# A change to a kernel

A Trainium2 kernel in Tile. Each change is traced through the code before it is run; then its result is given, and at the end why.

## The inputs

From the reference program:

~~~python
D_MODEL = 1024
BATCH = 1
SEQ = 1024
DEPTH = 2
N_EVEN = (DEPTH + 1) // 2
N_ODD = DEPTH // 2
ALPHA = (2 * DEPTH) ** 0.25
BETA = (8 * DEPTH) ** -0.25
LN_EPS = 1e-5
SC_WIDTH = D_MODEL
SC_KERNEL = 3
SSM_INNER = D_MODEL
SSM_HEADDIM = 64
SSM_HEADS = SSM_INNER // SSM_HEADDIM
SSM_GROUPS = 2
SSM_STATE = 128
SSM_CONV = 4
SSM_CHUNK = 128
SSM_XBC = SSM_INNER + 2 * SSM_GROUPS * SSM_STATE
MIX0_IN = 3 * SC_WIDTH + SSM_INNER + SSM_XBC + SSM_HEADS
MIX0_OUT = SC_WIDTH + SSM_INNER
FOX_HEADS = 16
FOX_HEADDIM = D_MODEL // FOX_HEADS
FOX_WIDTH = FOX_HEADS * FOX_HEADDIM
FOX_IN = 3 * FOX_WIDTH + FOX_HEADS
FOX_BLOCK = 128
D_FF = 2816
FFN_KERNEL = 3
kernel_name = 'hybrid_sconv_ssd_fox_deepnorm'
~~~

The reference program's inputs, by name, type and shape:

~~~text
x: float32 [1, 1024, 1024]
sc_ssm_w_in: float32 [1, 1024, 5648]
sc_conv_w: float32 [1, 3, 1024]
ssm_conv_w: float32 [1, 4, 1536]
ssm_conv_b: float32 [1, 1536]
ssm_dt_bias: float32 [1, 16]
ssm_a_log: float32 [1, 16]
ssm_d: float32 [1, 16]
ssm_norm_g: float32 [1, 1024]
sc_ssm_w_out: float32 [1, 2048, 1024]
fox_w_in: float32 [1, 1024, 3088]
fox_b_f: float32 [1, 16]
fox_w_out: float32 [1, 1024, 1024]
ffn_w_up: float32 [2, 1024, 5632]
ffn_conv_w: float32 [2, 3, 5632]
ffn_conv_b: float32 [2, 5632]
ffn_w_down: float32 [2, 2816, 1024]
ln_mix_g: float32 [2, 1024]
ln_mix_b: float32 [2, 1024]
ln_ffn_g: float32 [2, 1024]
ln_ffn_b: float32 [2, 1024]
~~~

## The kernel

This version passes the check below.

~~~python
import math
from contextlib import ExitStack
import concourse.bass as bass
import concourse.tile as tile
from concourse import mybir
from concourse._compat import with_exitstack
from concourse.masks import make_identity
F32 = mybir.dt.float32
F32R = mybir.dt.float32r
AF = mybir.ActivationFunctionType
ALU = mybir.AluOpType
PSUM = bass.MemoryType.PSUM
DRAM = bass.MemoryType.DRAM
P = 128
L = 1024
D = 1024
NT = L // P
KD = D // P
NH = 16
DFF = 2816
NFF = DFF // P
ALPHA = 4.0 ** 0.25
EPS = 1e-5
GF = 2
GO = 2
MASKED = 1e38
LAG = 1
FILL = 44
class Net:
    def __init__(self, ctx, tc, io):
        self.ctx, self.tc, self.nc, self.io = ctx, tc, tc.nc, io
        pool = lambda name, **k: ctx.enter_context(tc.tile_pool(name=name, **k))
        self.const = pool("const", bufs=1)
        self.xp = pool("xT", bufs=1)
        self.wp = pool("w", bufs=1)
        self.ps = pool("ps", bufs=1, space=PSUM)
        self.mm_next = 0
        self.low_engine = self.nc.vector
        self.dr = pool("dr", bufs=1, space=DRAM)
        self.small = pool("small", bufs=4)
        self.consts()
    def mm_ps(self, among=(0, 1, 2)):
        n = among[self.mm_next % len(among)]
        self.mm_next += len(among) > 1
        return self.ps.tile([P, L], F32, tag=f"mm{n}", name="mm")
    def sm_ps(self):
        return self.ps.tile([P, 512], F32, tag="sm", name="sm", bufs=2)
    def consts(self):
        nc, c, io = self.nc, self.const, self.io
        self.ident = c.tile([P, P], F32, name="ident")
        make_identity(nc, self.ident)
        self.tri = c.tile([P, P], F32, name="tri")
        nc.gpsimd.memset(self.tri, 1.0)
        nc.gpsimd.affine_select(out=self.tri, in_=self.tri, compare_op=ALU.is_ge, fill=0.0,
                                base=0, pattern=[[1, P]], channel_multiplier=-1)
        self.ones = c.tile([P, P], F32, name="ones")
        nc.gpsimd.memset(self.ones, 1.0)
        self.nhalf = c.tile([P, 16], F32, name="nhalf")
        nc.gpsimd.memset(self.nhalf, -0.5)
    def params(self):
        nc, c, io = self.nc, self.const, self.io
        def load(name, shape, src):
            t = c.tile(shape, F32, name=name)
            nc.sync.dma_start(t, src)
            return t
        self.ffn_cw = load("ffn_cw", [P, 2, 44, 3], io["ffn_conv_w"])
        self.ffn_cb = load("ffn_cb", [P, 2, 44], io["ffn_conv_b"])
        self.sc_cw = load("sc_cw", [P, 8, 3], io["sc_conv_w"])
        self.ssm_cw = load("ssm_cw", [P, 12, 4], io["ssm_conv_w"])
        self.ssm_cb = load("ssm_cb", [P, 12], io["ssm_conv_b"])
        self.norm_g = load("norm_g", [P, 8], io["ssm_norm_g"])
        row = lambda a: a.broadcast_to([P, a.shape[-1]])
        self.dt_bias = load("dt_bias", [P, NH], row(io["ssm_dt_bias"]))
        self.a_log = load("a_log", [P, NH], row(io["ssm_a_log"]))
        self.d_skip = load("d_skip", [P, NH], row(io["ssm_d"]))
        self.b_f = load("b_f", [P, NH], row(io["fox_b_f"]))
    def split(self, high, low, src, engine=None):
        self.nc.scalar.copy(high, src)
        (engine or self.nc.vector).tensor_sub(low, src, high.bitcast(F32))
    def weight(self, src, pool=None, bufs=2):
        raw = self.wp.tile([P, D], F32, tag="wraw", name="wraw", bufs=2)
        self.nc.sync.dma_start(raw, src)
        pool = pool or self.wp
        h = pool.tile([P, D], F32R, tag="wh", name="wh", bufs=bufs)
        l = pool.tile([P, D], F32R, tag="wl", name="wl", bufs=bufs)
        self.split(h, l, raw, self.low_engine)
        return h, l
    def new_xT(self):
        self.xh = self.xp.tile([P, KD, L], F32R, tag="xh", name="xh")
        self.xl = self.xp.tile([P, KD, L], F32R, tag="xl", name="xl")
        self.fresh = 3
    def project_steps(self, srcs, among=(0, 1, 2), each=48):
        nc = self.nc
        ws = [src if isinstance(src, tuple) else self.weight(src) for src in srcs]
        ps = [self.mm_ps(among) for _ in srcs]
        steps = [(k, t, n, half) for k in range(KD) for t in range(len(srcs)) for n in range(3) for half in range(2)]
        if len(srcs) == 1 and (self.fresh > 0 or len(among) == 1):
            self.fresh -= 1
            steps.sort(key=lambda s: s[3])
        for i, (k, t, n, half) in enumerate(steps):
            h, l = ws[t]
            w, x = ((h, self.xh), (h, self.xl), (l, self.xh))[n]
            hs = slice(half * 512, half * 512 + 512)
            nc.tensor.matmul(ps[t][:, hs], lhsT=w[:, k * P:(k + 1) * P], rhs=x[:, k, hs],
                             start=(k == 0 and n == 0), stop=(k == KD - 1 and n == 2))
            if i % each == each - 1:
                yield
        return ps
    def project(self, *srcs):
        steps = self.project_steps(srcs)
        while True:
            try:
                next(steps)
            except StopIteration as stop:
                return stop.value if len(srcs) > 1 else stop.value[0]
    def conv(self, out, ps, w, bias=None):
        nc = self.nc
        K = w.shape[-1]
        if bias is None:
            nc.scalar.activation(out, ps, AF.Copy, scale=w[:, K - 1:K])
        else:
            nc.scalar.activation(out, ps, AF.Identity, scale=w[:, K - 1:K], bias=bias)
        for s in range(1, K):
            nc.vector.scalar_tensor_tensor(out=out[:, s:], in0=ps[:, :L - s], scalar=w[:, K - 1 - s:K - s],
                                           in1=out[:, s:], op0=ALU.mult, op1=ALU.add)
    def down(self, ys, ws, evac):
        nc = self.nc
        for i in range(NT):
            ts = slice(i * P, (i + 1) * P)
            ps = self.mm_ps()
            for j, ((yh, yl), (wh, wl)) in enumerate(zip(ys, ws)):
                for n, (y, w) in enumerate(((yh, wh), (yh, wl), (yl, wh))):
                    for half in range(2):
                        hs = slice(half * 512, half * 512 + 512)
                        nc.tensor.matmul(ps[:, hs], lhsT=y[:, ts], rhs=w[:, hs],
                                         start=(j == 0 and n == 0), stop=(j == len(ys) - 1 and n == 2))
            evac(i, ps)
    def log1p_exp_neg_abs(self, x, tmp):
        nc, V = self.nc, self.nc.vector
        e, d, z, p = tmp
        nc.scalar.activation(e, x, AF.Abs)
        nc.scalar.activation(e, e, AF.Exp, scale=-1.0)
        V.tensor_scalar_add(d, e, 2.0)
        V.reciprocal(d, d)
        V.tensor_mul(d, d, e)
        V.tensor_mul(z, d, d)
        V.tensor_scalar_mul(p, z, 1.0 / 17)
        for c in (15, 13, 11, 9, 7, 5, 3):
            V.scalar_tensor_tensor(out=p, in0=p, scalar=1.0 / c, in1=z, op0=ALU.add, op1=ALU.mult)
        V.scalar_tensor_tensor(out=p, in0=p, scalar=1.0, in1=d, op0=ALU.add, op1=ALU.mult)
        return p
    def inv_sqrt(self, out, var, n):
        v = self.small.tile([P, n], F32, tag="isq", name="isq")
        self.nc.vector.tensor_scalar_add(v, var, EPS)
        self.nc.gpsimd.tensor_tensor(out, v, self.nhalf[:, :n], op=ALU.pow)
    def thin_weight(self, src):
        nc = self.nc
        raw = self.wp.tile([P, KD, P], F32, tag="wraw", name="wraw", bufs=2)
        nc.gpsimd.memset(raw, 0.0)
        nc.sync.dma_start(raw[:, :, :NH], src)
        h = self.wp.tile([P, D], F32R, tag="wh", name="wh", bufs=2)
        l = self.wp.tile([P, D], F32R, tag="wl", name="wl", bufs=2)
        self.split(h, l, raw.rearrange("p k c -> p (k c)"))
        return h, l
    def token_major_16(self, ps, t):
        nc = self.nc
        nc.scalar.copy(t[:NH], ps[:NH])
        tp = self.sm_ps()
        for i in range(NT):
            nc.tensor.transpose(tp[:, i * NH:(i + 1) * NH], t[:NH, i * P:(i + 1) * P], self.ident[:NH, :NH])
        return tp
    def ln_params(self, pool, g, b):
        lg = pool.tile([P, D], F32, name="lng")
        lb = pool.tile([P, D], F32, name="lnb")
        self.nc.sync.dma_start(lg, g.broadcast_to([P, D]))
        self.nc.sync.dma_start(lb, b.broadcast_to([P, D]))
        return lg, lb
    def layer_norm(self, r, rsum, lg, lb, junk):
        nc, V = self.nc, self.nc.vector
        t = lambda name: self.small.tile([P, 1], F32, tag=name, name=name)
        nm, sq, rs = t("nm"), t("sq"), t("rs")
        V.tensor_scalar_mul(nm, rsum, -1.0 / D)
        nc.scalar.activation(junk, r, AF.Square, bias=nm, accum_out=sq)
        V.scalar_tensor_tensor(out=r, in0=r, scalar=nm, in1=lg, op0=ALU.add, op1=ALU.mult)
        V.tensor_scalar(sq, sq, 1.0 / D, EPS, op0=ALU.mult, op1=ALU.add)
        nc.gpsimd.tensor_tensor(rs, sq, self.nhalf[:, :1], op=ALU.pow)
        V.scalar_tensor_tensor(out=r, in0=r, scalar=rs, in1=lb, op0=ALU.mult, op1=ALU.add)
    def to_xT(self, i, r):
        nc = self.nc
        ts = slice(i * P, (i + 1) * P)
        for q in range(2):
            ps = self.sm_ps()
            for k in range(4):
                nc.tensor.transpose(ps[:, k * P:(k + 1) * P], r[:, (4 * q + k) * P:(4 * q + k + 1) * P], self.ident)
            ks = slice(4 * q, 4 * q + 4)
            self.split(self.xh[:, ks, ts], self.xl[:, ks, ts], ps.rearrange("p (k t) -> p k t", k=4))
    def ffn(self, layer, r, last):
        nc, tc, io = self.nc, self.tc, self.io
        xh, xl = self.xh, self.xl
        with tc.tile_pool(name=f"ffn{layer}", bufs=1) as fp:
            lg, lb = self.ln_params(fp, io["ln_ffn_g"][layer], io["ln_ffn_b"][layer])
            junk = fp.tile([P, D], F32, tag="ug", name="junk", bufs=4)
            rsum = self.small.tile([P, NT], F32, tag="rsum", name="rsum", bufs=1)
            def up(j):
                t = []
                for c in (j, NFF + j):
                    ps = self.project(io["ffn_w_up"][layer, c])
                    a = fp.tile([P, L], F32, tag="ug", name="ug", bufs=4)
                    self.conv(a, ps, self.ffn_cw[:, layer, c], self.ffn_cb[:, layer, c:c + 1])
                    t.append(a)
                u, g = t
                nc.scalar.activation(g, g, AF.Silu)
                nc.vector.tensor_mul(u, u, g)
                h = fp.tile([P, L], F32R, tag="hh", name="hh", bufs=GF + 2)
                l = fp.tile([P, L], F32R, tag="hl", name="hl", bufs=GF + 2)
                self.split(h, l, u)
                return h, l
            ys = []
            for g in range(0, NFF, GF):
                first, final = g == 0, g + GF == NFF
                while len(ys) < (NFF if g + 2 * GF >= NFF else g + GF + 1):
                    ys.append(up(len(ys)))
                ws = [self.weight(io["ffn_w_down"][layer, j], fp, GF + 1) for j in range(g, g + GF)]
                if final and not last:
                    self.new_xT()
                def evac(i, ps):
                    nc.vector.scalar_tensor_tensor(out=r[i], in0=r[i], scalar=ALPHA if first else 1.0, in1=ps,
                                                   op0=ALU.mult, op1=ALU.add,
                                                   **({"accum_out": rsum[:, i:i + 1]} if final else {}))
                    if final:
                        self.layer_norm(r[i], rsum[:, i:i + 1], lg, lb, junk)
                        if last:
                            nc.sync.dma_start(io["out"][i * P:(i + 1) * P, :], r[i])
                        else:
                            self.to_xT(i, r[i])
                self.down(ys[g:g + GF], ws, evac)
    def mixer0(self):
        nc, tc, io = self.nc, self.tc, self.io
        V = nc.vector
        win = io["sc_ssm_w_in"]
        self.new_xT()
        self.fresh = 0
        first = []
        for k in range(KD):
            if k < 2:
                first.append(self.weight(win[32 + k]))
            raw = self.rp.tile([P, L], F32, tag=f"r{k}", name="xraw")
            nc.sync.dma_start(raw, io["xT"][k])
            self.split(self.xh[:, k, :], self.xl[:, k, :], raw)
        ya_d = self.dr.tile([8, P, L], F32, name="ya_d")
        acs_d = self.dr.tile([P, P], F32, name="acs_d")
        u_d = self.dr.tile([8, P, L], F32, name="u_d")
        with ExitStack() as s1:
            cq = s1.enter_context(tc.tile_pool(name="cq", bufs=1))
            xs = [self.rp.tile([P, D], F32, tag=f"r{c}", name=f"xs{c}") for c in range(NT)]
            with ExitStack() as s2:
                sp = s2.enter_context(tc.tile_pool(name="ssd", bufs=1))
                started = self.project(*first)
                self.params()
                sm = lambda name: sp.tile([P, P], F32, name=name)
                chead = lambda a: a.rearrange("p (c h) -> p c h", h=NH)
                over_c = lambda a: a.unsqueeze(1).broadcast_to([P, NT, NH])
                dps = self.token_major_16(self.project(self.thin_weight(io["sc_ssm_w_dt"])), cq.tile([P, L], F32, tag="cv", name="t16", bufs=2))
                dtr, dt, dta = sm("dtr"), sm("dt"), sm("dta")
                V.tensor_add(chead(dtr), chead(dps[:, :P]), over_c(self.dt_bias))
                lp = self.log1p_exp_neg_abs(dtr, [sm(n) for n in ("e", "d", "z", "p")])
                V.tensor_scalar_max(dtr, dtr, 0.0)
                V.scalar_tensor_tensor(out=dt, in0=lp, scalar=2.0, in1=dtr, op0=ALU.mult, op1=ALU.add)
                ea = self.small.tile([P, NH], F32, tag="ea", name="ea", bufs=1)
                nc.scalar.activation(ea, self.a_log, AF.Exp)
                V.scalar_tensor_tensor(out=chead(dta), in0=chead(dt), scalar=-1.0, in1=over_c(ea),
                                       op0=ALU.mult, op1=ALU.mult)
                aps = self.sm_ps()
                nc.tensor.matmul(aps[:, :P], lhsT=self.tri, rhs=dta, start=True, stop=True)
                acs, eacs, cd, dtd = sm("acs"), sm("eacs"), sm("cd"), sm("dtd")
                V.tensor_copy(acs, aps[:, :P])
                nc.scalar.activation(eacs, aps[:, :P], AF.Exp)
                tps = self.sm_ps()
                nc.tensor.matmul(tps[:, :P], lhsT=self.ones, rhs=dta, start=True, stop=True)
                nc.scalar.activation(cd, tps[:, :P], AF.Exp)
                V.tensor_sub(dtd, tps[:, :P], acs)
                nc.scalar.activation(dtd, dtd, AF.Exp)
                V.tensor_mul(dtd, dtd, dt)
                rps = self.sm_ps()
                nc.tensor.transpose(rps[:, :P], acs, self.ident)
                acsT = sm("acsT")
                V.tensor_copy(acsT, rps[:, :P])
                nc.sync.dma_start(acs_d, acsT)
                bch, cch, btok = [], [], []
                for j in range(12):
                    ps = started[j] if j < 2 else self.project(win[32 + j])
                    if j < 8:
                        a = cq.tile([P, L], F32, tag="cv", name="cv", bufs=2)
                    else:
                        a = sp.tile([P, L], F32, name=f"bc{j}")
                        (bch if j < 10 else cch).append(a)
                    self.conv(a, ps, self.ssm_cw[:, j], self.ssm_cb[:, j:j + 1])
                    nc.scalar.activation(a, a, AF.Silu)
                    if j >= 10:
                        continue
                    if j >= 8:
                        b = sp.tile([P, L], F32, name=f"btok{j - 8}")
                        btok.append(b)
                    for q in range(2):
                        tp = self.sm_ps()
                        for c in range(4):
                            nc.tensor.transpose(tp[:, c * P:(c + 1) * P], a[:, (4 * q + c) * P:(4 * q + c + 1) * P], self.ident)
                        if j >= 8:
                            nc.scalar.copy(b[:, q * 512:q * 512 + 512], tp)
                        else:
                            for c in range(4):
                                nc.scalar.copy(xs[4 * q + c][:, j * P:(j + 1) * P], tp[:, c * P:(c + 1) * P])
                state = [None, None]
                def ssd(c, g):
                    cs = slice(c * P, (c + 1) * P)
                    gs = slice(g * 512, g * 512 + 512)
                    hs = slice(c * NH + g * 8, c * NH + g * 8 + 8)
                    heads = lambda a: a.rearrange("p (h d) -> p h d", h=8)
                    per_head = lambda a, n: a[:, hs].unsqueeze(2).broadcast_to([P, 8, n])
                    xc = xs[c][:, gs]
                    R = sp.tile([P, L], F32, tag="R", name="R", bufs=3)
                    nc.sync.dma_start(R, acs_d[hs, :].rearrange("h t -> (h t)").unsqueeze(0).broadcast_to([P, L]))
                    for h in range(8):
                        V.tensor_scalar(R[:, h * P:(h + 1) * P], R[:, h * P:(h + 1) * P],
                                        acs[:, hs.start + h:hs.start + h + 1], 0.0, op0=ALU.subtract, op1=ALU.min)
                    nc.scalar.activation(R, R, AF.Exp)
                    cps = self.sm_ps()
                    nc.tensor.matmul(cps[:, :P], lhsT=bch[g][:, cs], rhs=cch[g][:, cs], start=True, stop=True)
                    cb = sp.tile([P, P], F32, tag="cb", name="cb", bufs=2)
                    V.tensor_mul(cb, cps[:, :P], self.tri)
                    V.tensor_mul(heads(R), heads(R), cb.unsqueeze(1).broadcast_to([P, 8, P]))
                    xdt = sp.tile([P, 512], F32, tag="xdt", name="xdt", bufs=2)
                    V.tensor_mul(heads(xdt), heads(xc), per_head(dt, 64))
                    yps = self.sm_ps()
                    for h in range(8):
                        nc.tensor.matmul(yps[:, h * 64:(h + 1) * 64], lhsT=R[:, h * P:(h + 1) * P],
                                         rhs=xdt[:, h * 64:(h + 1) * 64], start=True, stop=True)
                    if c < NT - 1:
                        xdd = sp.tile([P, 512], F32, tag="xdd", name="xdd", bufs=2)
                        V.tensor_mul(heads(xdd), heads(xc), per_head(dtd, 64))
                        sps = self.sm_ps()
                        nc.tensor.matmul(sps, lhsT=btok[g][:, cs], rhs=xdd, start=True, stop=True)
                    V.tensor_mul(heads(xc), heads(xc), self.d_skip[:, g * 8:g * 8 + 8].unsqueeze(2).broadcast_to([P, 8, 64]))
                    V.tensor_add(xc, xc, yps)
                    if c > 0:
                        ops = self.sm_ps()
                        nc.tensor.matmul(ops, lhsT=cch[g][:, cs], rhs=state[g], start=True, stop=True)
                        yo = sp.tile([P, 512], F32, tag="yo", name="yo", bufs=2)
                        V.tensor_mul(heads(yo), heads(ops), per_head(eacs, 64))
                        V.tensor_add(xc, xc, yo)
                    if c < NT - 1:
                        S = sp.tile([P, 512], F32, tag=f"S{g}", name=f"S{g}", bufs=2)
                        if c == 0:
                            V.tensor_copy(S, sps)
                        else:
                            V.tensor_mul(heads(S), heads(state[g]), per_head(cd, 64))
                            V.tensor_add(S, S, sps)
                        state[g] = S
                for j in range(8):
                    ps = self.project(win[8 + j])
                    cc = cq.tile([P, L], F32, tag="cv", name="cv", bufs=2)
                    nc.scalar.copy(cc, ps)
                    ps = self.project(win[16 + j])
                    V.tensor_mul(cc, cc, ps)
                    q = cq.tile([P, L], F32, tag="q", name="q", bufs=2)
                    self.conv(q, cc, self.sc_cw[:, j])
                    ps = self.project(win[j])
                    V.tensor_mul(q, q, ps)
                    nc.sync.dma_start(ya_d[j], q)
                    for g in range(2):
                        ssd(j, g)
            qps = self.sm_ps()
            for j in range(8):
                ps = self.project(win[24 + j])
                u = cq.tile([P, L], F32, tag="cv", name="u", bufs=2)
                nc.scalar.activation(u, ps, AF.Silu)
                for q in range(2):
                    tp = self.sm_ps()
                    hs = slice(q * 512, q * 512 + 512)
                    for c in range(4):
                        nc.tensor.transpose(tp[:, c * P:(c + 1) * P], xs[4 * q + c][:, j * P:(j + 1) * P], self.ident)
                    V.tensor_mul(u[:, hs], u[:, hs], tp)
                nc.sync.dma_start(u_d[j], u)
                sq = cq.tile([P, L], F32, tag="q", name="sq", bufs=2)
                nc.scalar.activation(sq, u, AF.Square)
                for i in range(NT):
                    nc.tensor.matmul(qps[:, j * 8 + i:j * 8 + i + 1], lhsT=sq[:, i * P:(i + 1) * P],
                                     rhs=self.ones[:, 0:1], start=True, stop=True)
            ms = self.small.tile([P, 16], F32, tag="ms", name="ms", bufs=1)
            V.tensor_reduce(out=ms.rearrange("p (g i) -> p g i", g=2),
                            in_=qps[:, :64].rearrange("p (g j i) -> p g i j", g=2, j=4),
                            axis=mybir.AxisListType.X, op=ALU.add)
            V.tensor_scalar_mul(ms, ms, 1.0 / 512)
            rstd = self.const.tile([P, 16], F32, name="rstd")
            self.inv_sqrt(rstd, ms, 16)
            r = [self.rp.tile([P, D], F32, tag=f"r{i}", name=f"r{i}") for i in range(NT)]
            for i in range(NT):
                nc.sync.dma_start(r[i], io["x"][i * P:(i + 1) * P, :])
            op = s1.enter_context(tc.tile_pool(name="op", bufs=1))
            lg, lb = self.ln_params(op, io["ln_mix_g"][0], io["ln_mix_b"][0])
            junk = cq.tile([P, D], F32, tag="q", name="junk", bufs=2)
            rsum = self.small.tile([P, NT], F32, tag="rsum", name="rsum", bufs=1)
            for g0 in range(0, 16, GO):
                ys, ws = [], []
                for j in range(g0, g0 + GO):
                    h = op.tile([P, L], F32R, tag="yh", name="yh", bufs=GO + 1)
                    l = op.tile([P, L], F32R, tag="yl", name="yl", bufs=GO + 1)
                    raw = op.tile([P, L], F32, tag="yr", name="yr", bufs=2)
                    nc.sync.dma_start(raw, ya_d[j] if j < 8 else u_d[j - 8])
                    if j < 8:
                        self.split(h, l, raw)
                    else:
                        gcol = self.norm_g[:, j - 8:j - 7]
                        nc.scalar.activation(h, raw, AF.Copy, scale=gcol)
                        V.scalar_tensor_tensor(out=l, in0=raw, scalar=gcol, in1=h.bitcast(F32),
                                               op0=ALU.mult, op1=ALU.subtract)
                    ys.append((h, l))
                    ws.append(self.weight(io["sc_ssm_w_out"][j], op, GO + 1))
                if g0 + GO == 16:
                    self.new_xT()
                def evac(i, ps):
                    if g0 == 0:
                        V.scalar_tensor_tensor(out=r[i], in0=r[i], scalar=ALPHA, in1=ps, op0=ALU.mult, op1=ALU.add)
                    elif g0 < 8:
                        V.tensor_add(r[i], r[i], ps)
                    else:
                        k = (g0 - 8) // 4 * 8 + i
                        V.scalar_tensor_tensor(out=r[i], in0=ps, scalar=rstd[:, k:k + 1], in1=r[i],
                                               op0=ALU.mult, op1=ALU.add,
                                               **({"accum_out": rsum[:, i:i + 1]} if g0 + GO == 16 else {}))
                    if g0 + GO == 16:
                        self.layer_norm(r[i], rsum[:, i:i + 1], lg, lb, junk)
                        self.to_xT(i, r[i])
                self.down(ys, ws, evac)
        return r
    def attention(self, r_in):
        nc, tc, io = self.nc, self.tc, self.io
        V = nc.vector
        win = io["fox_w_in"]
        x_d = self.x_d = self.dr.tile([L, D], F32, name="x_d")
        o_d = self.o_d = self.dr.tile([8, P, L], F32, name="o_d")
        cum_d = self.dr.tile([NH, NT, P], F32, name="cum_d")
        for i in range(NT):
            nc.sync.dma_start(x_d[i * P:(i + 1) * P, :], r_in[i])
        with tc.tile_pool(name="fox", bufs=1) as fp:
            scratch = [t[:, n * P:(n + 1) * P] for t in
                       [self.rp.tile([P, L], F32, tag=f"r{k}", name="scratch") for k in (6, 7)] for n in range(5)]
            tmp = scratch.pop
            mask = tmp()
            nc.gpsimd.memset(mask, 0.0)
            nc.gpsimd.affine_select(out=mask, in_=mask, compare_op=ALU.is_ge, fill=MASKED,
                                    base=0, pattern=[[-1, P]], channel_multiplier=1)
            maskr = fp.tile([P, P], F32R, name="maskr")
            V.tensor_copy(maskr, mask)
            identr = fp.tile([P, P], F32R, name="identr")
            V.tensor_copy(identr, self.ident)
            fps = self.token_major_16(self.project(self.thin_weight(io["fox_w_f"])), self.rp.tile([P, L], F32, tag="r5", name="t16"))
            fl = tmp()
            chead = lambda a: a.rearrange("p (c h) -> p c h", h=NH)
            V.tensor_add(chead(fl), chead(fps[:, :P]), self.b_f.unsqueeze(1).broadcast_to([P, NT, NH]))
            lp = self.log1p_exp_neg_abs(fl, [tmp() for _ in range(4)])
            V.tensor_scalar_min(fl, fl, 0.0)
            lf = tmp()
            V.scalar_tensor_tensor(out=lf, in0=lp, scalar=-2.0, in1=fl, op0=ALU.mult, op1=ALU.add)
            cps = self.sm_ps()
            for i in range(NT):
                for j in range(i + 1):
                    nc.tensor.matmul(cps[:, i * NH:(i + 1) * NH], lhsT=self.tri if j == i else self.ones,
                                     rhs=lf[:, j * NH:(j + 1) * NH], start=(j == 0), stop=(j == i))
            cum = tmp()
            V.tensor_copy(cum, cps[:, :P])
            tps = self.sm_ps()
            nc.tensor.transpose(tps[:, :P], cum, self.ident)
            cumT = tmp()
            V.tensor_copy(cumT, tps[:, :P])
            for i in range(NT):
                nc.sync.dma_start(cum_d[:, i, :], cumT[i * NH:(i + 1) * NH, :])
            half = [slice(0, 512), slice(512, L)]
            sides = [(slice(0, 64), slice(64, P)), (slice(64, P), slice(0, 64))]
            heads = {}
            def qkv(pr):
                pv, = yield from self.project_steps((win[16 + pr],), (0,), 4)
                vc = fp.tile([P, L], F32, tag="vc", name="vc", bufs=1)
                v = fp.tile([P, NT, 2, P], F32R, tag="v", name="v", bufs=2)
                for h in half:
                    nc.scalar.copy(vc[:, h], pv[:, h])
                yield
                tp = self.mm_ps((0,))
                for c in range(NT):
                    nc.tensor.transpose(tp[:, c * P:(c + 1) * P], vc[:, c * P:(c + 1) * P], self.ident)
                tv = tp.rearrange("p (c e d) -> p c e d", c=NT, e=2)
                for e in range(2):
                    self.split(v[:, :, e, 0:64], v[:, :, e, 64:128], tv[:, :, e, :])
                yield
                pk, = yield from self.project_steps((win[8 + pr],), (0,), 4)
                kl = fp.tile([P, L], F32R, tag="kl", name="kl", bufs=2)
                kh = [fp.tile([P, L], F32R, tag="kh", name="kh", bufs=3) for _ in range(2)]
                for h in half:
                    for e, (a, b) in enumerate(sides):
                        self.split(kh[e][a, h], kl[a, h], pk[a, h])
                        nc.scalar.copy(kh[e][b, h], pk[a, h])
                yield
                pq, = yield from self.project_steps((win[pr],), (0,), 4)
                q = [fp.tile([P, L], F32R, tag="q", name="q", bufs=3) for _ in range(2)]
                for h in half:
                    for e, (a, b) in enumerate(sides):
                        nc.scalar.activation(q[e][a, h], pq[a, h], AF.Copy, scale=-0.125)
                        V.scalar_tensor_tensor(out=q[e][b, h], in0=pq[a, h], scalar=-0.125, in1=q[e][a, h].bitcast(F32),
                                               op0=ALU.mult, op1=ALU.subtract)
                heads[pr] = q, kh, kl, v
            ring = {}
            def rotating(name, slots):
                n = ring[name] = ring.get(name, -1) + 1
                pool, tag = slots[n % len(slots)]
                return pool.tile([P, L], F32, tag=tag, name=name)
            bias, probs, out = {}, {}, {}
            def scores(pr, e, i):
                q, kh, kl, _ = heads[pr]
                n = (i + 1) * P
                ts = slice(i * P, n)
                es = slice(e * 64, e * 64 + 64)
                if i == 0:
                    cb = bias[pr, e] = rotating("cb", [(self.rp, "r7"), (fp, "cb1")])
                    nc.sync.dma_start(cb, cum_d[2 * pr + e].rearrange("c t -> (c t)").unsqueeze(0).broadcast_to([P, L]))
                cb = bias[pr, e]
                sps = self.mm_ps((1, 2))
                for m, (a, k) in enumerate(((q[e], kh[e]), (q[e][es], kl[es]))):
                    for b in range(0, n, 512):
                        bs = slice(b, min(b + 512, n))
                        nc.tensor.matmul(sps[:, bs], lhsT=a[:, ts], rhs=k[:, bs], start=(m == 0),
                                         stop=(m == 1 and bs.stop < n))
                nc.tensor.matmul(sps[:, ts], lhsT=identr, rhs=maskr, start=False, stop=True)
                s = probs[pr, e, i] = rotating("s", [(self.rp, "r4"), (self.rp, "r5"), (fp, "s2")])
                mn = self.small.tile([P, 1], F32, tag="mn", name="mn")
                V.tensor_tensor_reduce(out=s[:, :n], in0=sps[:, :n], in1=cb[:, :n], op0=ALU.add,
                                       op1=ALU.min, scale=1.0, scalar=3e38, accum_out=mn)
                sm = self.small.tile([P, 1], F32, tag="sum", name="sum")
                nc.scalar.activation(s[:, :n], s[:, :n], AF.Exp, scale=-1.0, bias=mn, accum_out=sm)
                V.reciprocal(sm, sm)
                V.tensor_scalar_mul(s[:, :n], s[:, :n], sm)
            def weigh(pr, e, i):
                g = i // 2
                if i % 2 == 0:
                    out[pr, e, g] = [self.rp.tile([P, 4, 256], F32R, tag=f"r{n}", name="p") if g % 2 == 0 else
                                     fp.tile([P, 4, 256], F32R, tag="p", name="p", bufs=4)
                                     for n in range(2 * (g // 2 + 1))]
                pt, s = out[pr, e, g], probs.pop((pr, e, i))
                for b in range(0, i + 1, 4):
                    m = min(4, i + 1 - b)
                    tp = self.sm_ps()
                    for c in range(m):
                        nc.tensor.transpose(tp[:, c * P:(c + 1) * P], s[:, (b + c) * P:(b + c + 1) * P], self.ident)
                    tv = tp[:, :m * P].rearrange("p (c t) -> p c t", c=m)
                    cs = slice(i % 2 * P, i % 2 * P + P)
                    self.split(pt[b // 2][:, :m, cs], pt[b // 2 + 1][:, :m, cs], tv)
            def values(pr, e, g):
                v = heads[pr][3]
                pt = out.pop((pr, e, g))
                if (e, g) == (0, 0):
                    out[pr] = self.rp.tile([P, L], F32, tag="r6", name="o")
                o = out[pr]
                ops = self.sm_ps()
                for j in range(2 * g + 2):
                    cs = slice(P if j == 2 * g + 1 else 0, 256)
                    for m in range(2):
                        nc.tensor.matmul(ops[:, cs], lhsT=v[:, j, e, :], rhs=pt[j // 4 * 2 + m][:, j % 4, cs],
                                         start=(j == 0 and m == 0), stop=(j == 2 * g + 1 and m == 1))
                ot = fp.tile([64, 256], F32, tag="ot", name="ot", bufs=2)
                nc.scalar.copy(ot, ops[64:128, :256])
                V.tensor_add(o[e * 64:e * 64 + 64, g * 256:g * 256 + 256], ops[0:64, :256], ot)
                if (e, g) == (1, 3):
                    nc.sync.dma_start(o_d[pr], out.pop(pr))
            for _ in qkv(0):
                pass
            items = [(pr, e, i) for pr in range(8) for e in range(2) for i in range(NT)]
            filler, done, owed = None, 0, 0.0
            for n in range(len(items) + LAG + 1):
                if n < len(items):
                    pr, e, i = items[n]
                    if (e, i) == (0, 0):
                        for _ in filler or ():
                            pass
                        filler = qkv(pr + 1) if pr < 7 else iter(())
                    scores(*items[n])
                    owed += FILL * (i + 1) / 72
                    while owed >= 1:
                        next(filler, None)
                        owed -= 1
                if 0 <= n - LAG < len(items):
                    weigh(*items[n - LAG])
                if n > LAG and items[n - LAG - 1][2] % 2:
                    pr, e, i = items[n - LAG - 1]
                    values(pr, e, i // 2)
    def mixer1_out(self):
        nc, tc, io = self.nc, self.tc, self.io
        V = nc.vector
        x_d, o_d = self.x_d, self.o_d
        r = [self.rp.tile([P, D], F32, tag=f"r{i}", name=f"r{i}") for i in range(NT)]
        for i in range(NT):
            nc.sync.dma_start(r[i], x_d[i * P:(i + 1) * P, :])
        with tc.tile_pool(name="op2", bufs=1) as op:
            lg, lb = self.ln_params(op, io["ln_mix_g"][1], io["ln_mix_b"][1])
            junk = op.tile([P, D], F32, name="junk")
            rsum = self.small.tile([P, NT], F32, tag="rsum", name="rsum", bufs=1)
            for g0 in range(0, 8, GO):
                ys, ws = [], []
                for j in range(g0, g0 + GO):
                    h = op.tile([P, L], F32R, tag="yh", name="yh", bufs=GO + 1)
                    l = op.tile([P, L], F32R, tag="yl", name="yl", bufs=GO + 1)
                    raw = op.tile([P, L], F32, tag="yr", name="yr", bufs=2)
                    nc.sync.dma_start(raw, o_d[j])
                    self.split(h, l, raw)
                    ys.append((h, l))
                    ws.append(self.weight(io["fox_w_out"][j], op, GO + 1))
                if g0 + GO == 8:
                    self.new_xT()
                def evac(i, ps):
                    V.scalar_tensor_tensor(out=r[i], in0=r[i], scalar=ALPHA if g0 == 0 else 1.0, in1=ps,
                                           op0=ALU.mult, op1=ALU.add,
                                           **({"accum_out": rsum[:, i:i + 1]} if g0 + GO == 8 else {}))
                    if g0 + GO == 8:
                        self.layer_norm(r[i], rsum[:, i:i + 1], lg, lb, junk)
                        self.to_xT(i, r[i])
                self.down(ys, ws, evac)
        return r
    def run(self):
        self.rp = self.ctx.enter_context(self.tc.tile_pool(name="r", bufs=1))
        r = self.mixer0()
        self.ffn(0, r, False)
        self.attention(r)
        r = self.mixer1_out()
        self.ffn(1, r, True)
@with_exitstack
def trunk(ctx, tc, io):
    Net(ctx, tc, io).run()
def _inputs(a):
    import numpy as np
    c = np.ascontiguousarray
    cols = lambda w: c(w.reshape(8, P, -1, P).transpose(2, 1, 0, 3).reshape(-1, P, D))
    rows = lambda w: c(w.reshape(-1, P, w.shape[-1]))
    by_ch = lambda w: c(w.reshape(-1, w.shape[-1] // P, P).transpose(2, 1, 0))
    thin = lambda w: c(w.reshape(8, P, NH).transpose(1, 0, 2))
    x = a["x"][0]
    w0, w1 = a["sc_ssm_w_in"][0], a["fox_w_in"][0]
    return {
        "x": c(x),
        "xT": c(x.T.reshape(8, P, L)),
        "sc_ssm_w_in": cols(w0[:, :5632]),
        "sc_ssm_w_dt": thin(w0[:, 5632:]),
        "sc_conv_w": by_ch(a["sc_conv_w"][0]),
        "ssm_conv_w": by_ch(a["ssm_conv_w"][0]),
        "ssm_conv_b": c(a["ssm_conv_b"][0].reshape(12, P).T),
        "ssm_dt_bias": c(a["ssm_dt_bias"]),
        "ssm_a_log": c(a["ssm_a_log"]),
        "ssm_d": c(a["ssm_d"]),
        "ssm_norm_g": c(a["ssm_norm_g"][0].reshape(8, P).T),
        "sc_ssm_w_out": rows(a["sc_ssm_w_out"][0]),
        "fox_w_in": cols(w1[:, :3072]),
        "fox_w_f": thin(w1[:, 3072:]),
        "fox_b_f": c(a["fox_b_f"]),
        "fox_w_out": rows(a["fox_w_out"][0]),
        "ffn_w_up": c(np.stack([cols(w) for w in a["ffn_w_up"]])),
        "ffn_conv_w": c(np.stack([by_ch(w) for w in a["ffn_conv_w"]], 1)),
        "ffn_conv_b": c(a["ffn_conv_b"].reshape(2, 44, P).transpose(2, 0, 1)),
        "ffn_w_down": c(np.stack([rows(w) for w in a["ffn_w_down"]])),
        "ln_mix_g": c(a["ln_mix_g"][:, None]),
        "ln_mix_b": c(a["ln_mix_b"][:, None]),
        "ln_ffn_g": c(a["ln_ffn_g"][:, None]),
        "ln_ffn_b": c(a["ln_ffn_b"][:, None]),
    }
def build(arrays):
    import concourse.bacc as bacc
    nc = bacc.Bacc("TRN2", target_bir_lowering=False, num_devices=1)
    io = {n: nc.dram_tensor(f"in_{n}", a.shape, mybir.dt.from_np(a.dtype), kind="ExternalInput").ap()
          for n, a in arrays.items()}
    io["out"] = nc.dram_tensor("out", (L, D), F32, kind="ExternalOutput").ap()
    with tile.TileContext(nc) as tc:
        trunk(tc, io)
    return nc
def kernel(**inputs):
    import numpy as np
    from concourse.bass_utils import run_bass_kernel_spmd
    arrays = _inputs({n: np.asarray(a) for n, a in inputs.items()})
    nc = build(arrays)
    r = run_bass_kernel_spmd(nc, [{f"in_{n}": a for n, a in arrays.items()}], core_ids=[0])
    return r.results[0]["out"].reshape(1, L, D)
~~~

## The check

Each version is built for the chip and then run in the instruction-level simulator with its race detector on. The run must end, and the outputs must be finite and agree with the reference within bounds. A version can fail by a data race, a semaphore race, a deadlock, NaN or inf, wrong values, a read of memory that it has not written, or a refusal by the build. The simulator fills memory that was never written with NaN and refuses most reads of bytes that still belong to an earlier tile. Tile gives a tile its slot at its first write; tiles of one tag take their slots in the order in which the code first writes them, while other ready work may be reordered; a deadlock over slots is found when the kernel is built.

## Change 1, to the kernel above

~~~diff
--- before.py
+++ after.py
@@ -25,7 +25,8 @@
 GO = 2
 MASKED = 1e38
 LAG = 1
-FILL = 44
+FILL = 36
+LEAD = 0
 class Net:
     def __init__(self, ctx, tc, io):
         self.ctx, self.tc, self.nc, self.io = ctx, tc, tc.nc, io
@@ -478,41 +479,73 @@
             half = [slice(0, 512), slice(512, L)]
             sides = [(slice(0, 64), slice(64, P)), (slice(64, P), slice(0, 64))]
             heads = {}
-            def qkv(pr):
-                pv, = yield from self.project_steps((win[16 + pr],), (0,), 4)
-                vc = fp.tile([P, L], F32, tag="vc", name="vc", bufs=1)
-                v = fp.tile([P, NT, 2, P], F32R, tag="v", name="v", bufs=2)
-                for h in half:
-                    nc.scalar.copy(vc[:, h], pv[:, h])
-                yield
-                tp = self.mm_ps((0,))
-                for c in range(NT):
-                    nc.tensor.transpose(tp[:, c * P:(c + 1) * P], vc[:, c * P:(c + 1) * P], self.ident)
-                tv = tp.rearrange("p (c e d) -> p c e d", c=NT, e=2)
-                for e in range(2):
-                    self.split(v[:, :, e, 0:64], v[:, :, e, 64:128], tv[:, :, e, :])
-                yield
-                pk, = yield from self.project_steps((win[8 + pr],), (0,), 4)
-                kl = fp.tile([P, L], F32R, tag="kl", name="kl", bufs=2)
-                kh = [fp.tile([P, L], F32R, tag="kh", name="kh", bufs=3) for _ in range(2)]
-                for h in half:
-                    for e, (a, b) in enumerate(sides):
-                        self.split(kh[e][a, h], kl[a, h], pk[a, h])
-                        nc.scalar.copy(kh[e][b, h], pk[a, h])
-                yield
-                pq, = yield from self.project_steps((win[pr],), (0,), 4)
-                q = [fp.tile([P, L], F32R, tag="q", name="q", bufs=3) for _ in range(2)]
-                for h in half:
-                    for e, (a, b) in enumerate(sides):
-                        nc.scalar.activation(q[e][a, h], pq[a, h], AF.Copy, scale=-0.125)
-                        V.scalar_tensor_tensor(out=q[e][b, h], in0=pq[a, h], scalar=-0.125, in1=q[e][a, h].bitcast(F32),
+            tiles, places = {}, [self.mm_ps((0,))[:, h] for h in half]
+            def evacuations(pr, kind, n):
+                h, ps = half[n], places[n]
+                if n == 0:
+                    if kind == "v":
+                        tiles["vc"] = fp.tile([P, L], F32, tag="vc", name="vc", bufs=1)
+                        tiles["v"] = fp.tile([P, NT, 2, P], F32R, tag="v", name="v", bufs=2)
+                    elif kind == "k":
+                        tiles["kl"] = fp.tile([P, L], F32R, tag="kl", name="kl", bufs=2)
+                        tiles["kh"] = [fp.tile([P, L], F32R, tag="kh", name="kh", bufs=3) for _ in range(2)]
+                    else:
+                        tiles["q"] = [fp.tile([P, L], F32R, tag="q", name="q", bufs=3) for _ in range(2)]
+                if kind == "v":
+                    vc, v = tiles["vc"], tiles["v"]
+                    nc.scalar.copy(vc[:, h], ps)
+                    yield
+                    for c in range(4):
+                        nc.tensor.transpose(ps[:, c * P:(c + 1) * P], vc[:, (4 * n + c) * P:(4 * n + c + 1) * P], self.ident)
+                    tv = ps.rearrange("p (c e d) -> p c e d", c=4, e=2)
+                    for e in range(2):
+                        yield
+                        self.split(v[:, 4 * n:4 * n + 4, e, 0:64], v[:, 4 * n:4 * n + 4, e, 64:128], tv[:, :, e, :])
+                    return
+                for e, (a, b) in enumerate(sides):
+                    if kind == "k":
+                        kh, kl = tiles["kh"][e], tiles["kl"]
+                        self.split(kh[a, h], kl[a, h], ps[a])
+                        nc.scalar.copy(kh[b, h], ps[a])
+                    else:
+                        q = tiles["q"][e]
+                        nc.scalar.activation(q[a, h], ps[a], AF.Copy, scale=-0.125)
+                        V.scalar_tensor_tensor(out=q[b, h], in0=ps[a], scalar=-0.125, in1=q[a, h].bitcast(F32),
                                                op0=ALU.mult, op1=ALU.subtract)
-                heads[pr] = q, kh, kl, v
+                    if e == 0:
+                        yield
+                if kind == "q" and n == 1:
+                    heads[pr] = tiles["q"], tiles["kh"], tiles["kl"], tiles["v"]
+            def projections():
+                work = [(pr, kind, base + pr) for pr in range(8) for kind, base in (("v", 16), ("k", 8), ("q", 0))]
+                ready, pending = self.weight(win[work[0][2]]), iter(())
+                for u, (pr, kind, _) in enumerate(work):
+                    w, ready = ready, None
+                    for n in range(2):
+                        for m in range(KD * 3):
+                            k, t = divmod(m, 3)
+                            a, x = ((w[0], self.xh), (w[0], self.xl), (w[1], self.xh))[t]
+                            nc.tensor.matmul(places[n], lhsT=a[:, k * P:(k + 1) * P], rhs=x[:, k, half[n]],
+                                             start=(m == 0), stop=(m == KD * 3 - 1))
+                            if m % 4 == 3:
+                                next(pending, None)
+                                yield
+                            if m == 12 and n == 0 and u + 1 < len(work):
+                                ready = self.weight(win[work[u + 1][2]])
+                        for _ in pending:
+                            pass
+                        pending = evacuations(pr, kind, n)
+                for _ in pending:
+                    yield
             ring = {}
             def rotating(name, slots):
                 n = ring[name] = ring.get(name, -1) + 1
                 pool, tag = slots[n % len(slots)]
                 return pool.tile([P, L], F32, tag=tag, name=name)
+            banks = [t[:, h] for t in [self.mm_ps((n,)) for n in (1, 2)] for h in half]
+            def next_bank():
+                banks.append(banks.pop(0))
+                return banks[-1]
             bias, probs, out = {}, {}, {}
             def scores(pr, e, i):
                 q, kh, kl, _ = heads[pr]
@@ -523,17 +556,18 @@
                     cb = bias[pr, e] = rotating("cb", [(self.rp, "r7"), (fp, "cb1")])
                     nc.sync.dma_start(cb, cum_d[2 * pr + e].rearrange("c t -> (c t)").unsqueeze(0).broadcast_to([P, L]))
                 cb = bias[pr, e]
-                sps = self.mm_ps((1, 2))
+                parts = [(slice(b, min(b + 512, n)), next_bank()) for b in range(0, n, 512)]
                 for m, (a, k) in enumerate(((q[e], kh[e]), (q[e][es], kl[es]))):
-                    for b in range(0, n, 512):
-                        bs = slice(b, min(b + 512, n))
-                        nc.tensor.matmul(sps[:, bs], lhsT=a[:, ts], rhs=k[:, bs], start=(m == 0),
+                    for bs, ps in parts:
+                        nc.tensor.matmul(ps[:, :bs.stop - bs.start], lhsT=a[:, ts], rhs=k[:, bs], start=(m == 0),
                                          stop=(m == 1 and bs.stop < n))
-                nc.tensor.matmul(sps[:, ts], lhsT=identr, rhs=maskr, start=False, stop=True)
+                w = ts.start % 512
+                nc.tensor.matmul(parts[-1][1][:, w:w + P], lhsT=identr, rhs=maskr, start=False, stop=True)
                 s = probs[pr, e, i] = rotating("s", [(self.rp, "r4"), (self.rp, "r5"), (fp, "s2")])
                 mn = self.small.tile([P, 1], F32, tag="mn", name="mn")
-                V.tensor_tensor_reduce(out=s[:, :n], in0=sps[:, :n], in1=cb[:, :n], op0=ALU.add,
-                                       op1=ALU.min, scale=1.0, scalar=3e38, accum_out=mn)
+                for bs, ps in parts:
+                    V.tensor_tensor_reduce(out=s[:, bs], in0=ps[:, :bs.stop - bs.start], in1=cb[:, bs], op0=ALU.add,
+                                           op1=ALU.min, scale=1.0, scalar=mn if bs.start else 3e38, accum_out=mn)
                 sm = self.small.tile([P, 1], F32, tag="sum", name="sum")
                 nc.scalar.activation(s[:, :n], s[:, :n], AF.Exp, scale=-1.0, bias=mn, accum_out=sm)
                 V.reciprocal(sm, sm)
@@ -570,17 +604,13 @@
                 V.tensor_add(o[e * 64:e * 64 + 64, g * 256:g * 256 + 256], ops[0:64, :256], ot)
                 if (e, g) == (1, 3):
                     nc.sync.dma_start(o_d[pr], out.pop(pr))
-            for _ in qkv(0):
-                pass
             items = [(pr, e, i) for pr in range(8) for e in range(2) for i in range(NT)]
-            filler, done, owed = None, 0, 0.0
+            filler, owed = projections(), LEAD
             for n in range(len(items) + LAG + 1):
                 if n < len(items):
                     pr, e, i = items[n]
-                    if (e, i) == (0, 0):
-                        for _ in filler or ():
-                            pass
-                        filler = qkv(pr + 1) if pr < 7 else iter(())
+                    while pr not in heads:
+                        next(filler, None)
                     scores(*items[n])
                     owed += FILL * (i + 1) / 72
                     while owed >= 1:
~~~

### Trace

1. Hunks in order.
- Constants: `FILL` 44 to 36, new `LEAD = 0`.
- `qkv` is replaced by `evacuations` and `projections`. One PSUM tile `places` (mm0 halves) is held for all of attention. Tags vc (1), v (2), kl (2), kh (3), q (3) are unchanged. Weight tags wraw, wh, wl (2 each) are prefetched at `m == 12`.
- `banks`: mm1 and mm2 are allocated once and used as four rotating 512-column halves.
- `scores`: per-part matmuls, the mask at `w = ts.start % 512`, a chained `tensor_tensor_reduce` with `scalar=mn`.
- Driver: one generator, `while pr not in heads: next(filler, None)`.

2. `places = [self.mm_ps((0,))[:, h] for h in half]`. Is this one tile or two? The comprehension evaluates `self.mm_ps((0,))` once per `h`, so it is called twice. Step 1 was wrong on this point. There are two tiles, A and B, each `[P, L]` F32 with tag `mm0`, and `places[0] = A[:, 0:512]`, `places[1] = B[:, 512:1024]`. The pool is `pool("ps", bufs=1, space=PSUM)` and `mm_ps` passes no `bufs`, so tag mm0 has one slot. PSUM count: mm0, mm1 and mm2 take 2 banks each, sm takes 2 x 1, total 8 banks, the whole PSUM. No second mm0 slot exists.

3. `banks = [t[:, h] for t in [self.mm_ps((n,)) for n in (1, 2)] for h in half]`. The inner list is built first, so there is one tile per tag (mm1, mm2) and each is sliced twice. That gives two tiles in two slots, and this line has none of the doubling of step 2.

4. Lifetimes of A and B in `projections`. Each unit does 24 matmuls per half.
- u=0 (pr 0, v), n=0: the matmuls write `places[0]`, and A takes the mm0 slot at this first write. Then `pending = evacuations(0,"v",0)`.
- u=0, n=1: m=0 writes `places[1]`, the first write of B, which needs the mm0 slot. A slot is released only after all accessors of the tile holding it.
- Accessors of A: the copy `vc[:, h] <- ps` at m=3, the transposes into `ps` at m=7, the splits at m=11 and m=15, then the n=0 matmuls of u=1 to u=23 with their evacuations.
So B cannot be placed until A's last access, the evacuation of (pr 7, q, n=0). Can every access of A be finished without B? That needs a test against the dependencies, because ready work may be reordered.

5. The weight slots. `self.weight` allocates wh and wl with `bufs=2`. Call them w0 (u=0), w1 (u=1, traced at m=12 of u=0, n=0) and w2 (traced during u=1, n=0).
- w0 is read by `lhsT=a[:, k * P:(k + 1) * P]` in both the n=0 and the n=1 matmuls of u=0. The n=1 matmuls write B.
- w1 is read likewise by the u=1, n=1 matmuls into B.
- w2 needs a wh slot, and both are held by w0 and w1 until their B matmuls run.
- The u=2, n=0 matmuls write A and read w2.
The cycle: B's first write waits for A's release; A's release waits for the u=2, n=0 matmuls; those wait for w2; w2 waits for w0 or w1 to be released; both wait for matmuls into B. No ordering of ready work breaks this cycle.

6. A second cycle runs through `vc` (`bufs=1`). The pr 0 tile `vc` is written at `vc[:, 512:1024]` from B and read by the n=1 transposes into B. The pr 1 tile `vc` is first written from A in `evacuations(1,"v",0)` and needs that single slot. A's release includes this read, so it again depends on B. The wh cycle alone is already enough.

7. Generator pacing, for trace-time faults that could come before scheduling. Each unit yields 12 times. `heads[0]` is set at the end of `evacuations(0,"q",1)`. That generator is stepped at m=3 of u=3 (e=0, then a yield) and at m=7 (e=1, then the assignment), which is yield 38. At that point `tiles["v"]` still holds pr 0, since the pr 1 v tiles are made in `evacuations(1,"v",0)`, first stepped during u=3, n=1. `tiles["kh"]` and `tiles["kl"]` change only in u=4. Per pr, `owed` gains 36 x 72 / 72 = 36, equal to 3 x 12 yields, which resolves the new `FILL`. For pr 7 the final `for _ in pending: yield` runs the last evacuation and sets `heads[7]`, so the `while` ends. No Python error and no endless loop appear.

8. Slot order of kh and q at 3 bufs, as it would stand if A and B were placeable. With a lead of 38 yields, k of pr 1 (u=4, yields 49 to 60) is evacuated at n=0 on yield 55 for e=0 and yield 56 for e=1. That is 17 to 18 yields into pr 0. The yields owed after e=0 total 36 x 36 / 72 = 18, so the e=1 write lands after `scores(0,0,7)`, the last reader of `kh[0]` of pr 0. The fourth kh tile therefore finds a slot that is freed by earlier-traced work. The q tiles are written later still, which leaves more room.

9. Scores. i=0: one part of 128 columns, `w = 0`. i=4: n=640, parts 0:512 and 512:640, `w = 0` in the second bank. i=7: `w = 384`, columns 384:512. Each part opens with `start=(m == 0)` in its own bank. The Trainium skill, page "PSUM — Partial Sum Buffer", states that a first matmul clears the written bits of only the bank that holds its output, so the two parts do not disturb each other. The mask matmul adds onto columns that m=0 wrote. The first reduce seeds with 3e38 and writes `mn` before the second reads it as `scalar`. Whether the builder accepts `mn` as both pointer scalar and `accum_out` is not decided by the printed lines, and the Trainium skill does not say.

10. The v transposes write into `ps` after the scalar copy has read it. `tv` has shape (4, 2, 64) = 512 columns, matching `v[:, 4n:4n+4, e, 0:64]`. The k and q evacuations read `ps[a]`, 64 partitions x 512, against `kh[a, h]` and `q[a, h]`. The shapes agree with the removed block.

11. Weighing. The double allocation under tag mm0 (steps 2, 4, 5) puts two tiles with overlapping lifetimes on one slot, with a closed wait cycle through wh and wl and another through vc. This holds on every schedule and is met at build time, before any simulation. The possible refusal of `scalar=mn` is unsupported by the printed lines and ranks below it. The forecast is a deadlock over slots, found when the kernel is built.

Verdict before the run: it deadlocks (chance of passing: 3 in 100).

### Result

The version deadlocked.

~~~text
DeadlockException: Deadlock detected!
Tile mm_9593 (needed by I-9632, InstMatmult from kernel.py::528) is waiting for a slot of tag 'mm0' of pool 'ps' (bufs=1); all of that tag's slots are held by mm_9592.
Tile wh_9689 (needed by I-9691, InstTensorCopy from kernel.py::79) is waiting for a slot of tag 'wh' (without tag= or offset=, a tile's tag is its name) of pool 'w' (bufs=2); all of that tag's slots are held by wh_9598, wh_9617.
Tile wraw_9860 (needed by I-9861, InstDMACopy from kernel.py::83) is waiting for a slot of tag 'wraw' (without tag= or offset=, a tile's tag is its name) of pool 'w' (bufs=2); all of that tag's slots are held by wraw_9687, wraw_9758.
Tile cb_10459 (needed by I-10460, InstDMACopy from kernel.py::557) is waiting for a slot of tag 'r7' of pool 'r' (bufs=1); all of that tag's slots are held by cb_9817.
Tile cb_10808 (needed by I-10809, InstDMACopy from kernel.py::557) is waiting for a slot of tag 'cb1' of pool 'fox' (bufs=1); all of that tag's slots are held by cb_10131.
If the tiles on a line above must be live at the same time, raise bufs= for their tag or give some of them another tag.
  line 714, in kernel: nc = build(arrays)
  line 707, in build: with tile.TileContext(nc) as tc:
~~~

## Trying a fix

Steps 2, 4 and 5 found it: mm_9593 is tile B, waiting for the one `mm0` slot, held by tile A, mm_9592; wh_9689 is w2, waiting behind wh_9598 and wh_9617, w0 and w1. `places` has to slice one tile twice, as `banks` already does.

~~~diff
--- before.py
+++ after.py
@@ -480,5 +480,5 @@
             sides = [(slice(0, 64), slice(64, P)), (slice(64, P), slice(0, 64))]
             heads = {}
-            tiles, places = {}, [self.mm_ps((0,))[:, h] for h in half]
+            tiles, places = {}, [t[:, h] for t in [self.mm_ps((0,))] for h in half]
             def evacuations(pr, kind, n):
                 h, ps = half[n], places[n]
~~~

One tile now fills the `mm0` slot, so writes to its second half need no new slot; the weight, `vc` and `cb` waits drain in turn. PSUM stays at eight banks. `kh` with three slots and `q` with three still find earlier readers that do not depend on the new tiles. The main remaining risk is the chained reduce with `scalar=mn` and `accum_out=mn`, never reached before, either refused or seeded differently. A pass is more likely than not. Chance of passing: 82 in 100.

The patched version passed the check.

The pass confirms that one `mm0` tile sliced twice cures the fault. It adds no order and gives up no part of the change; the patched version was not run on a chip. It also shows that `scalar=mn` with `accum_out=mn` is accepted and gives values within bounds. The forecast's "never reached before" is false for tracing: the failing build had already traced that call. It stopped before any program was complete, so the rest of the build and the simulation were new for it.

## Why change 1 failed

The rule comes from the code and the message: tiles of one tag that must be live together need as many slots as there are tiles, and a call in a comprehension's element runs once per item. The original kernel also used `mm_ps((0,))`, but it allocated one tile per projection, or per set of v transposes, used both halves of it and finished with it before the next.

On a chip. The build stops while the instructions are being ordered, so no program exists and nothing reaches a chip.

The trace in hindsight. Step 2 decided it, with steps 4 and 5 closing the cycle; all three hold. Step 1's "One PSUM tile `places`" is false: there are two tiles, as step 2 corrected. Recounted and correct: 8 banks, 12 yields per unit, `heads[0]` at yield 38, k evacuation at yields 55 and 56, 36 and 18 yields owed. Step 6's `vc` cycle is real but is not in the message, and it rests on the same double allocation, which the patched version lacks. Step 9's doubt on `scalar=mn` with `accum_out=mn` is settled: the patched version keeps that line and passes. Its pass also agrees with the slot order of step 8.

To carry over. When a change keeps pool tiles live across other work, as when it hoists them out of a loop, count how many times the allocating call is evaluated (a call in a comprehension's element runs once per item) and compare the tiles live together with that tag's `bufs`.
